# A change to a kernel

A Trainium2 kernel in raw Bass. Each change is traced through the code before it is run; then its result is given, and at the end why.

## The inputs

From the reference program:

~~~python
D_MODEL = 1024
BATCH = 1
SEQ = 1024
DEPTH = 1
GRID_W = 64
CTX_LEN = 256
A_HEAD_DIM = 64
A_HEADS = D_MODEL // A_HEAD_DIM
A_WIDTH = A_HEADS * A_HEAD_DIM
A_DECAY_LORA = 64
A_ICLR_LORA = 64
A_CONV = 3
R_QK_DIM = 256
R_HEADS = D_MODEL // R_QK_DIM
R_V_DIM = 2 * R_QK_DIM
R_QK_WIDTH = R_HEADS * R_QK_DIM
R_V_WIDTH = R_HEADS * R_V_DIM
R_CHUNK = 128
ROPE_BASE = 10000.0
NORM_EPS = 1e-6
A_GN_EPS = 64e-5
R_GN_EPS = 1e-5
L2_EPS = 1e-12
IN_SIZES = (3 * A_WIDTH, A_WIDTH, 2 * A_DECAY_LORA, 2 * A_ICLR_LORA,
            R_QK_WIDTH, R_QK_WIDTH, R_V_WIDTH, R_V_WIDTH, D_MODEL, D_MODEL)
N_IN = sum(IN_SIZES)
_first_inputs = first_inputs
_narrow_inputs = first_inputs
MIX_WIDTH = D_MODEL
ATTN_HEADS = 4
QK_HEAD_DIM = 64
V_HEAD_DIM = 2 * QK_HEAD_DIM
ATTN_WIDTH = ATTN_HEADS * V_HEAD_DIM
QK_WIDTH = ATTN_HEADS * 2 * QK_HEAD_DIM
ROT_DIM = QK_HEAD_DIM // 4
ROPE_THETA = 500000.0
QBLOCK = 128
RNN_WIDTH = MIX_WIDTH - ATTN_WIDTH
RNN_HEADS = 8
RNN_CONV_WIDTH = 4
def setup_inputs(seed=0):
    out = dict(first_inputs(seed))
    for name, value in second_inputs(seed + 1).items():
        if name != "x":
            out[name + "_2"] = value
    return out
def setup_inputs(seed=0):
    import zlib
    import numpy as np
    out = dict(_drawn_inputs(seed))
    spreads = {}
    factors = {}
    for name, (base, spread) in spreads.items():
        noise = np.random.default_rng([zlib.crc32(name.encode()), seed]).standard_normal(out[name].shape)
        drawn = base * np.exp(spread * noise) if base else spread * noise
        out[name] = jnp.asarray(drawn.astype(out[name].dtype))
    for name, factor in factors.items():
        out[name] = (out[name] * factor).astype(out[name].dtype)
    return out
~~~

## The kernel

This version passes the check below. Parts that the changes do not touch are left out, as marked.

~~~python
from contextlib import ExitStack
import numpy as np
import concourse.bass as bass
from concourse import mybir
F32 = mybir.dt.float32
F32R = mybir.dt.float32r
I32 = mybir.dt.int32
ALU = mybir.AluOpType
ACT = mybir.ActivationFunctionType
AX = mybir.AxisListType
P = 128
D = 1024
T = 1024
# ... lines 14 to 21 left out
PARAMS = [("norm_w", 8), ("ada_b", 24), ("c", 8), ("c_ctx", 8), ("conv_r", 24), ("conv_k", 24), ("conv_v", 24),
          ("w0", 16), ("a0", 16), ("k_k", 8), ("k_a", 8), ("r_k", 8), ("a_ln_w", 8), ("a_ln_b", 8),
          ("r_ln_w", 16), ("r_ln_b", 16), ("final_w", 8),
          ("norm1_w", 8), ("q_w", 1), ("k_w", 1), ("lam", 4), ("subln", 1), ("conv_rnn_w", 16), ("conv_rnn_b", 4),
          ("b_a", 4), ("b_x", 4), ("lru", 4), ("rnn_w", 4), ("norm2_w", 8), ("conv_f_w", 144), ("conv_f_b", 48),
          ("r_decay", 8)]
COL = {}
_n = 0
for _name, _w in PARAMS:
    COL[_name] = _n
# ... lines 32 to 34 left out
class Steps:
    def __init__(self, eng, sem, it=0, per=0, base=0):
        self.eng, self.sem, self.it, self.per, self.base, self.n = eng, sem, it, per, base, 0
    def done(self, ins):
        self.n += 1
        ins.then_inc(self.sem, 1)
        return ins
    def wait(self, back=0):
        self.eng.wait_ge(self.sem, self.it * self.per + (self.base + self.n - back))
def rep(ap, n):
    return ap.unsqueeze(1).to_broadcast([ap.shape[0], n, ap.shape[1]])
def loop(eng, rounds, body):
    if rounds == 1:
        body(0)
    else:
        with eng.Fori(0, rounds) as i:
            body(i)
class Ring:
    def __init__(self, nc, ctx):
        self.nc, self.uses = nc, 0
        sem = lambda n: ctx.enter_context(nc.semaphore(n))
# ... lines 56 to 69 left out
    def load(self, eng, src, i, per, l, split=False):
        if split:
            eng.wait_ge(self.cut, i * per + (self.split_base + l + 1))
        else:
            eng.wait_ge(self.free, i * per + (self.base - self.split_base + l + 1))
        b = (self.base + l) % NBUF
        eng.dma_start(self.buf[:, b], src).then_inc(self.full[b], 16)
    def landed(self, eng, i, per, l):
        n = self.base + l
        eng.wait_ge(self.full[n % NBUF], i * (16 * per // NBUF) + 16 * (n // NBUF + 1))
# ... lines 80 to 90 left out
    def split_first(self, eng, scalar):
# ... lines 92 to 94 left out
        if scalar:
            self.landed(eng, 0, 0, 0)
            self.nc.scalar.activation(hi, raw, ACT.Copy).then_inc(self.hi_done, 1)
        else:
            eng.wait_ge(self.hi_done, n + 1)
# ... lines 100 to 105 left out
        done = self.hi_part if k != self.order[-1] else self.hi_done
# ... lines 107 to 151 left out
def norm_inputs(nc, G, ring, xT, ada_w, w_first, u, uhl):
    MS, MT, CA, SP, SQ = 16, 24, 2 * HALF, TA // 2, TA // 4
    with ExitStack() as ctx:
        sb = lambda n, s: ctx.enter_context(nc.sbuf_tensor(n, s, F32))
        sem = lambda n: ctx.enter_context(nc.semaphore(n))
        par, ones, mod, eps, cst = G["par"], G["ones"], G["mod"], G["eps"], G["cst"]
# ... lines 158 to 172 left out
        conds = par[:, COL["c"]:COL["c"] + 16].rearrange("p (a b) -> p a b", a=2)
        with nc.Block() as block:
# ... lines 175 to 247 left out
            def _(dve):
# ... lines 249 to 260 left out
                b0, w0 = COL["ada_b"], COL["norm_w"]
# ... lines 262 to 300 left out
def project(nc, G, ring, u, uhl, w_in, w_rv, w_lora, proj, v_tok, X):
# ... lines 302 to 338 left out
    with ExitStack() as ctx:
        sb = lambda n, s: ctx.enter_context(nc.sbuf_tensor("pr_" + n, s, F32))
        sem = lambda n: ctx.enter_context(nc.semaphore("pr_" + n))
        par, epsv, cst = G["par"], G["eps"], G["cst"]
        K = lambda n: cst[:, CST[n] * P:(CST[n] + 1) * P]
        PC = lambda n, i: par[:, COL[n] + i:COL[n] + i + 1]
# ... lines 345 to 355 left out
        by = lambda t: t.rearrange("p (a b) -> p a b", b=P)
# ... lines 357 to 374 left out
        was = lambda e, eng, n, q: M[e].wait(eng, 0, f"{n}.{q}")
# ... lines 376 to 378 left out
        with nc.Block() as block:
            @block.sync
            def _(sp):
                def load(l):
                    ring.load(sp, w_in[l] if l < NF else w_rv[l - NF], 0, 0, l, split=True)
                def store(j):
                    l, m, c, w = jobs[j]
                    sp.wait_ge(taken[who[j]], nth[j])
                    if l < NF:
                        dst = proj[tile_of(j), :, c:c + w]
                    else:
                        dst = v_tok[(l - NF) // 2, m * P:(m + 1) * P, (l - NF) % 2 * CH:((l - NF) % 2 + 1) * CH]
                    sp.dma_start(dst, stage[:, j % NS, 0:w]).then_inc(stored[j % NS], 16)
# ... lines 392 to 429 left out
                for j in range(NJ + 1):
                    if j < NJ and first[jobs[j][0]] == j and jobs[j][0] + 2 < NF + NV:
                        load(jobs[j][0] + 2)
                    if j and kinds[j - 1] != "lora":
                        store(j - 1)
# ... lines 435 to 621 left out
            def _(dve):
# ... lines 623 to 643 left out
                def tap(n, e, k, name):
                    i, part = UNITS[n]
                    w = PARTS[part][1]
                    dst = {"k": k_, "v": v_, "r": r_}[e][:, 0:w]
                    ins = V.scalar_tensor_tensor(dst, raw[part][:, "kvr".index(e), k:k + w], PC(f"conv_{e}", i + 8 * k), dst, ALU.mult, ALU.add)
                    did("dve", ins, n, name)
# ... lines 650 to 681 left out
                def portion(n, p):
# ... lines 683 to 685 left out
                    if p == 1:
                        was("act", dve, n, "tk")
                        tap(n, "k", 1, "ck1")
                        was("dve", dve, n, "ck1")
                        tap(n, "k", 2, "ck")
                        was("act", dve, n, "tv")
                        tap(n, "v", 1, "cv1")
                        was("dve", dve, n, "cv1")
                        tap(n, "v", 2, "cv")
                    elif p == 2 and x_part:
                        was("act", dve, n, "tr")
                        tap(n, "r", 1, "cr1")
                        was("dve", dve, n, "cr1")
                        tap(n, "r", 2, "cr")
# ... lines 700 to 729 left out
                a, b = COL["r_k"], COL["r_ln_b"] + 16
# ... lines 731 to 734 left out
                for y, q in ((0, "w0"), (1, "a0")):
                    V.tensor_scalar(der[:, y], par[:, COL[q]:COL[q] + 16], 0.5, None, ALU.mult).then_inc(der_ready, 1)
                V.tensor_scalar(der[:, 2, 0:8], par[:, COL["k_a"]:COL["k_a"] + 8], 0.5, None, ALU.mult).then_inc(der_ready, 1)
                V.tensor_scalar(der[:, 2, 8:16], par[:, COL["k_a"]:COL["k_a"] + 8], -0.5, 1.0, ALU.mult, ALU.add).then_inc(der_ready, 1)
                V.tensor_scalar(der[:, 3, 0:8], par[:, COL["k_a"]:COL["k_a"] + 8], -1.0, 2.0, ALU.mult, ALU.add).then_inc(der_ready, 1)
# ... lines 740 to 747 left out
class Marks:
    def __init__(self, nc, ctx, name, names):
        self.sem = ctx.enter_context(nc.semaphore(name)) if ctx is not None else nc.alloc_semaphore(name)
# ... lines 751 to 758 left out
    def done(self, ins, name):
        assert self.names[self.n % len(self.names)] == name, (self.names[self.n % len(self.names)], name)
        self.n += 1
        ins.then_inc(self.sem, 1)
    def wait(self, eng, i, name):
        eng.wait_ge(self.sem, i * len(self.names) + self.at[name])
# ... lines 765 to 784 left out
def rwkv(nc, G, proj, Xd, oa, v_tok, rope):
    with nc.cleanup_on_exit(), ExitStack() as ctx:
        sb = lambda n, s, d=F32: ctx.enter_context(nc.sbuf_tensor("b_" + n, s, d))
        sem = lambda n: nc.alloc_semaphore("b_" + n)
        cst, par = G["cst"], G["par"]
        K = lambda n: cst[:, CST[n] * P:(CST[n] + 1) * P]
        PC = lambda n, i: par[:, COL[n] + i:COL[n] + i + 1]
# ... lines 792 to 796 left out
        Vv = [even["V"], sb("V", [P, TA])[:]]
# ... lines 798 to 855 left out
        before = lambda i, n: (i, n - 1) if n else (i - 1, 4)
        after = lambda i, n: ((i, n + 1) if n < 4 else (i + 1, 0)) if (i, n) != UNITS_B[-1] else None
# ... lines 858 to 862 left out
        with nc.Block() as block:
            @block.sync
            def _(sp):
# ... lines 866 to 888 left out
                def store(i):
                    pool_t.wait(sp, i, "o4")
                    sp.dma_start(oa[i], o[i % 2][:]).then_inc(stored, 16)
# ... lines 892 to 900 left out
                for i in range(HP):
# ... lines 902 to 905 left out
                    for n in range(1, 5):
# ... lines 907 to 911 left out
                        if n == 3 and i:
                            store(i - 1)
# ... lines 914 to 1302 left out
                    dve_t.done(V.tensor_tensor(t, t, osq[:], ALU.mult), "on")
# ... lines 1304 to 1437 left out
def retention(nc, G, ring, proj, v_tok, rope, oa, orr, w_next):
    NH = R_HEADS
    BWD = [9, 8, 7, 6, 5, 4, 3, 2, 1]
    with nc.cleanup_on_exit(), ExitStack() as ctx:
        sb = lambda n, s: ctx.enter_context(nc.sbuf_tensor("c_" + n, s, F32))
        sem = lambda n: nc.alloc_semaphore("c_" + n)
        cst, par, epsv = G["cst"], G["par"], G["eps"]
# ... lines 1445 to 1455 left out
        on = sb("on", [P, 2, HALF])
        og = sb("og", [P, 2, 4, P])
        gr = sb("gr", [P, 2, 4, HALF])
        sm = sb("sm", [P, 2, P])
# ... lines 1460 to 1472 left out
        s_done, sm_done, o_done, added, bn_done, ba_done, root, rec, nm_done, on_done, tr_done, og_done, out_done, stored = (
            sem(n) for n in ("s", "sm", "o", "add", "bn", "ba", "root", "rec", "nm", "on", "tr", "og", "out", "stored"))
# ... lines 1475 to 1481 left out
        with nc.Block() as block:
# ... lines 1483 to 1536 left out
            def _(act):
                A = nc.scalar.activation
                A(lg[:].rearrange("p a b -> p (a b)"), par[:, COL["r_decay"]:COL["r_decay"] + 8], ACT.Exp).then_inc(lg_exp, 1)
# ... lines 1540 to 1562 left out
                def feature(i, t):
# ... lines 1564 to 1566 left out
                    for f in range(4):
                        c = 4 * i + f
                        ins = A(og[:, t % 2, f], ps[:, 6, f * P:(f + 1) * P], ACT.Identity,
                                scale=par[:, COL["r_ln_w"] + c:COL["r_ln_w"] + c + 1], bias=par[:, COL["r_ln_b"] + c:COL["r_ln_b"] + c + 1])
# ... lines 1571 to 1600 left out
            def _(pe):
# ... lines 1602 to 1662 left out
                def o(i, t):
# ... lines 1664 to 1671 left out
                    mmul(dst, sm[:, t % 2], v[t], start=True, stop=False)
# ... lines 1673 to 1710 left out
            def _(dve):
# ... lines 1712 to 1772 left out
                def scored(i, t):
# ... lines 1774 to 1777 left out
                    V.tensor_tensor(sm[:, t % 2], ps[:, 2 + t % 2, 0:P], DT[:, i], ALU.mult).then_inc(sm_done, 1)
# ... lines 1779 to 1789 left out
                def invert(i, t):
                    dve.wait_ge(root, at(i, t))
                    V.reciprocal(rs[:, t % 2:t % 2 + 1], rs[:, t % 2:t % 2 + 1]).then_inc(rec, 1)
# ... lines 1793 to 1834 left out
class Cut:
# ... lines 1836 to 1843 left out
    def wait(self, eng, tiles):
        eng.wait_ge(self.lo_ready, self.base + tiles)
HK = 4
A_HEADS = 4
RT = 4
LRU_PAD = 3
# ... lines 1850 to 1863 left out
def mix(nc, G, ring, oa, orr, w_a, w_r, w_o, gates, xT, w2, w_v2, a1, qk, v, xg, x2, rope, table, mask, mask_dram):
# ... lines 1865 to 1867 left out
    with ExitStack() as ctx:
        sem = lambda n: ctx.enter_context(nc.semaphore(f"mx_{n}"))
        sb = lambda n, s, d=F32: ctx.enter_context(nc.sbuf_tensor(f"mx_{n}", s, d))
        par, mod, ones, epsv = G["par"], G["mod"], G["ones"], G["eps"]
# ... lines 1872 to 1878 left out
        xr = xg[:, 0:RT * (LRU_PAD + T)].rearrange("p (k t) -> p k t", k=RT)
        gr = xg[:, RT * (LRU_PAD + T):].rearrange("p (k t) -> p k t", k=RT)
# ... lines 1881 to 1902 left out
        place = lambda j: (qk[:, j // 2] if j < 16 else xr[:, j // 2 - 8, LRU_PAD:] if j < 24 else gr[:, j // 2 - 12])[:, (j % 2) * HALF:(j % 2 + 1) * HALF]
        weight = lambda p: w_a[2 * p:2 * p + 2] if p < 2 else w_r[2 * (p - 2):2 * (p - 2) + 2] if p < MP else w_o[2 * (p - MP):2 * (p - MP) + 2]
        gate_part = {1: 0, MP - 1: 1}
        with nc.Block() as block:
# ... lines 1907 to 1923 left out
            def _(pool):
# ... lines 1925 to 1933 left out
                for k in range(KT):
# ... lines 1935 to 1940 left out
                    if k == 3:
                        pool.wait_ge(stored, 16 * KT)
                        nc.gpsimd.memset(xr[:, :, 0:LRU_PAD], 0.0).then_inc(padded, 1)
                pool.wait_ge(padded, 1)
                pool.wait_ge(table_in, 32)
            def source(eng, p, k):
                n = HK * p + k
                if p >= MP:
                    if eng is not None:
                        eng.wait_ge(gated, KT + n - HK * MP + 1)
                    return merged[:, n - HK * MP]
                if eng is not None:
                    eng.wait_ge(raw_in[n % 2], 16 * (n // 2 + 1))
# ... lines 1954 to 2121 left out
            def _(dve):
# ... lines 2123 to 2128 left out
                def turn_head(k, last):
                    x = qk[:, k]
                    if not last:
                        dve.wait_ge(h_root, k + 1)
                        dve.wait_ge(cleared, 2)
                        w = qw[:] if k < 4 else par[:, COL["k_w"]:COL["k_w"] + 1]
# ... lines 2135 to 2145 left out
                f0, n0 = COL["final_w"], COL["norm1_w"]
# ... lines 2147 to 2160 left out
                            if p:
                                dve.wait_ge(taken, j - 15)
                            if p == MP and m == 0 and h == 0:
                                dve.wait_ge(init_in, 16 * KT)
                            if p in (0, 2):
                                ins = V.tensor_copy(dst[:, m, cols], ps[:, j % NB])
                            elif p < MP:
                                ins = V.tensor_tensor(dst[:, m, cols], ps[:, j % NB], dst[:, m, cols], ALU.add)
                            else:
                                ins = V.scalar_tensor_tensor(dst[:, m, cols], ps[:, j % NB], mod[:, 16 + m, 0:1], dst[:, m, cols], ALU.mult, ALU.add)
                            ins.then_inc(taken, 1)
                        if p in gate_part:
                            n = KT * gate_part[p] + m
                            dve.wait_ge(sg_in[n % 2], 16 * (n // 2 + 1))
                            dve.wait_ge(taken, j + 1)
                            ins = V.tensor_tensor(dst[:, m], dst[:, m], sg[:, n % 2], ALU.mult)
                            if gate_part[p]:
                                ins.then_inc(mul, 1)
                                dve.wait_ge(mul, m + 1)
                                ins = V.tensor_tensor(merged[:, m], merged[:, m], dst[:, m], ALU.add)
                            ins.then_inc(gated, 1)
                        if m % 4 == 0:
                            ring.split_lo(dve, 2 * p + m // 4 + 1)
                        if p < LAST:
                            if m % 2 == 0:
                                lo(p + 1, m // 2)
                        else:
                            weigh(m)
                            if m:
                                lo_y(m - 1)
                lo_y(KT - 1)
                ring.split_lo(dve, 2 * RP + 1)
                dve.wait_ge(root, 3)
                dve.wait_ge(spread, 2)
                for h in range(2):
                    cols = slice(h * HALF, (h + 1) * HALF)
                    ins = V.scalar_tensor_tensor(s_row[:, cols], ps[:, 6 + h], 1.0 / D, r_row[:, cols], ALU.mult, ALU.mult)
                ins.then_inc(stat, 1)
                dve.wait_ge(stat, 1)
                V.tensor_tensor(s_row, s_row, r_row, ALU.mult).then_inc(stat, 1)
                dve.wait_ge(root, 5)
                V.tensor_tensor(s_row, s_row, r_row, ALU.mult).then_inc(s_ready, 1)
                dve.wait_ge(s_ready, 1)
                for j in range(32):
                    if j == 16:
                        dve.wait_ge(stored, 16 * KT)
                    dve.wait_ge(made, N1 + j + 1)
                    V.tensor_tensor(place(j), ps[:, (N1 + j) % NB], s_row[:, (j % 2) * HALF:(j % 2 + 1) * HALF], ALU.mult).then_inc(taken, 1)
                    if j and j % 4 == 0:
                        ring.split_lo(dve, 2 * RP + j // 4 + 1)
                    if 6 <= j < 10:
                        for k in (2 * j - 12, 2 * j - 11):
                            V.scalar_tensor_tensor(other[:, k], other[:, k], par[:, f0 + k:f0 + k + 1], r_row, ALU.mult, ALU.mult).then_inc(x2_ready, 1)
                    if j == 5:
                        V.memset(swap, 0.0).then_inc(cleared, 1)
                        V.tensor_scalar(qw[:], par[:, COL["q_w"]:COL["q_w"] + 1], -(64 ** -0.5), None, ALU.mult).then_inc(cleared, 1)
                    if j == 8:
                        dve.wait_ge(spread, 3)
                        V.tensor_copy(tk[:], ps[:, 7, 0:8]).then_inc(stat, 1)
                    if 12 <= j < 28:
                        turn_head((j - 12) // 2, j % 2)
                ring.split_lo(dve, 2 * RP + 9)
                dve.wait_ge(h_done, KT)
                dve.wait_ge(taken, N1 + 32)
        cut.base += HK * RP + KT
        ring.end(2 * RP + 10, split=True)
def heads_kept(ring):
    return ring.buf[:, (ring.base + 1) % NBUF].rearrange("p k c -> p (k c)").rearrange("p (a t) -> p a t", a=2)
def attend(nc, G, ring, qk, v, mask, w_a, w_x, xr, gr, cat, w_next):
    LAM0 = 0.8 - 0.6
    with nc.cleanup_on_exit(), ExitStack() as ctx:
# ... lines 2232 to 2238 stand in the diff
        id_r, mask_r = sb("id_r", [P, P], F32R), sb("mask_r", [P, P], F32R)
        raw, sq = sb("raw", [P, 2, 8, P]), sb("sq", [P, 8, P])
        ms, fac, sub_w = sb("ms", [P, 8]), sb("fac", [P, 8]), sb("sub_w", [P, 1])
        out = heads_kept(ring)
# ... lines 2243 to 2249 stand in the diff
        K = lambda n: G["cst"][:, CST[n] * P:(CST[n] + 1) * P]
        units = [(h, t) for h in range(A_HEADS) for t in range(T // P)]
        NU = len(units)
        lam_s, lam_e, scores, nb_ready, exp_ready, diff, turned, aT_ready, made, taken, lstep, rounded = (
            sem(m) for m in ("lam_s", "lam_e", "scores", "nb", "exp", "diff", "turned", "aT", "made", "taken", "lstep", "rounded"))
        squared, meaned, log_ready, root, scaled, flipped, head_out = (
            sem(m) for m in ("sq", "mean", "log", "root", "scaled", "flipped", "out"))
        w_in, e_ready, l_ready, hb_ready, cstep, conv = (sem(m) for m in ("w", "e", "l", "hb", "cstep", "conv"))
        gate_a, gate_x, th_a, th_x, ex, ex2, tn, u_ready, m_ready, rt, scan, y_ready = (
            sem(m) for m in ("gate_a", "gate_x", "th_a", "th_x", "ex", "ex2", "tn", "u", "m", "rt", "scan", "y"))
        y_stored, head_stored = ([sem(f"{n}{b}") for b in range(2)] for n in ("y_stored", "stored"))
        S = ps[:, 0:4].rearrange("p (c b) f -> p c (b f)", c=2)
        TR = ps[:, 4:6].rearrange("p a f -> p (a f)")
        warm = ctx.enter_context(nc.sbuf_tensor("at_warm", [P, 1], F32))
        flat_at = lambda h, x: ps[:, 4 + x] if h + 1 == A_HEADS else ps[:, 1 + 2 * x]
        with nc.Block() as block:
            @block.sync
            def _(sp):
                sp.dma_start(wg[:, 0], w_a).then_inc(w_in, 16)
                sp.dma_start(wg[:, 1], w_x).then_inc(w_in, 16)
                ring.load(sp, w_next[0], 0, 0, 0, split=True)
                for k in range(RT):
                    sp.wait_ge(y_ready, k + 1)
                    sp.dma_start(cat[:, 4 + k], y[:, k % 2]).then_inc(y_stored[k % 2], 16)
                for b in range(2):
# ... lines 2275 to 2283 stand in the diff
            def _(pe):
                pe.wait_ge(lstep, 1)
                nc.tensor.matmul(ps[:, 7, 0:2], K("heads64"), lp[:], start=True, stop=True).then_inc(lam_s, 1)
                pe.wait_ge(rounded, 2)
                def sc(n):
                    h, t = units[n]
                    w = (t + 1) * P
                    if n >= 1:
                        pe.wait_ge(exp_ready, 2 * n)
                    if t == 4:
                        pe.wait_ge(th_x, h + 1)
                    for b in range(0, w, HALF):
                        for c in range(2):
                            r = slice(64 * c, 64 * c + 64)
                            nc.tensor.matmul(S[:, c, b:min(w, b + HALF)], qk[r, h, t * P:(t + 1) * P],
                                             qk[r, 4 + h, b:min(w, b + HALF)], start=True, stop=b + HALF < w)
                    for c in range(2):
                        nc.tensor.matmul(S[:, c, t * P:w], id_r[:], mask_r[:], start=False, stop=True).then_inc(scores, 1)
                def tr(n):
                    h, t = units[n]
                    pe.wait_ge(diff, n + 1)
                    if n >= 1:
                        pe.wait_ge(aT_ready, n)
                    for b in range(t + 1):
                        mm = nc.tensor.transpose(TR[:, b * P:(b + 1) * P], p[:, n % 2, 0, b * P:(b + 1) * P], K("ident"))
                    mm.then_inc(turned, 1)
                def av(n):
                    h, t = units[n]
                    pe.wait_ge(aT_ready, n + 1)
                    if n >= 2:
                        pe.wait_ge(taken, n - 1)
                    else:
                        pe.wait_ge(lam_e, 1)
                    for b in range(t + 1):
                        mm = nc.tensor.matmul(ps[:, 6 + n % 2, 0:P], aT[:, n % 2, b], v[:, b, h * P:(h + 1) * P], start=b == 0, stop=b == t)
# ... lines 2319 to 2325 stand in the diff
                            pe.wait_ge(w_in, 32)
                        else:
                            pe.wait_ge(exp_ready, 16 * k)
                    else:
                        pe.wait_ge(th_a, k + 1)
                    for half in range(2):
                        mm = nc.tensor.matmul(ps[:, 1 + 2 * half], wg[:, x, k], xc[k % 2][:, half * HALF:(half + 1) * HALF], start=True, stop=True)
                    mm.then_inc(gate_x if x else gate_a, 1)
                def flip(h):
                    pe.wait_ge(scaled, h + 1)
                    for t in range(8):
                        mm = nc.tensor.transpose(flat_at(h, t // 4)[:, t % 4 * P:(t % 4 + 1) * P], raw[:, h % 2, t], K("ident"))
                    mm.then_inc(flipped, 1)
                for n in range(NU):
                    h, t = units[n]
                    sc(n)
                    if t == 1:
                        gates(h, 0)
                    if t == 2:
                        gates(h, 1)
# ... lines 2346 to 2357 stand in the diff
                flip(A_HEADS - 1)
            @block.scalar
            def _(act):
                A = nc.scalar.activation
                act.wait_ge(lam_s, 1)
                A(lam[:, 0:2], ps[:, 7, 0:2], ACT.Exp).then_inc(lam_e, 1)
                act.wait_ge(hb_ready, 1)
                A(l0[:, 1], l0[:, 0], ACT.Exp, scale=-1.0).then_inc(e_ready, 1)
                act.wait_ge(e_ready, 1)
# ... lines 2367 to 2378 stand in the diff
                    if n >= 2:
                        act.wait_ge(made, n - 1)
                    A(aT[:, n % 2].rearrange("p a b -> p (a b)")[:, 0:w], TR[:, 0:w], ACT.Copy).then_inc(aT_ready, 1)
                def take(n):
                    h, t = units[n]
                    act.wait_ge(made, n + 1)
                    if t == 0 and h >= 2:
                        act.wait_ge(flipped, h - 1)
                    A(raw[:, h % 2, t], ps[:, 6 + n % 2, 0:P], ACT.Copy).then_inc(taken, 1)
                def square(h):
                    act.wait_ge(taken, 8 * h + 8)
                    if h:
                        act.wait_ge(meaned, h)
                    A(sq[:], raw[:, h % 2], ACT.Square).then_inc(squared, 1)
                def norm(h):
                    act.wait_ge(meaned, h + 1)
                    A(fac[:], ms[:], ACT.Ln, bias=G["eps"][:, 0:1]).then_inc(log_ready, 1)
                    act.wait_ge(log_ready, h + 1)
                    A(fac[:], fac[:], ACT.Exp, scale=-0.5).then_inc(root, 1)
                def end(h):
                    act.wait_ge(flipped, h + 1)
                    if h >= 2:
                        act.wait_ge(head_stored[h % 2], 16 * (h // 2))
                    A(out[:, h % 2, 0:HALF], flat_at(h, 0), ACT.Copy, scale=sub_w[:])
                    A(out[:, h % 2, HALF:T], flat_at(h, 1), ACT.Copy, scale=sub_w[:]).then_inc(head_out, 1)
                def open_a(k):
                    act.wait_ge(gate_a, k + 1)
                    if k:
                        act.wait_ge(tn, k)
                    A(ra[:, 0:HALF], ps[:, 1], ACT.Tanh, scale=0.5, bias=hb[:, 0, k:k + 1])
                    A(ra[:, HALF:T], ps[:, 3], ACT.Tanh, scale=0.5, bias=hb[:, 0, k:k + 1]).then_inc(th_a, 1)
                def open_x(k):
                    act.wait_ge(gate_x, k + 1)
                    if k:
                        act.wait_ge(scan, k)
                    A(ix[:, 0:HALF], ps[:, 1], ACT.Tanh, scale=0.5, bias=hb[:, 1, k:k + 1])
                    A(ix[:, HALF:T], ps[:, 3], ACT.Tanh, scale=0.5, bias=hb[:, 1, k:k + 1]).then_inc(th_x, 1)
                def decay(k):
                    act.wait_ge(th_a, k + 1)
                    if k:
                        act.wait_ge(scan, k)
                    A(aa[:], ra[:], ACT.Exp, scale=hb[:, 2, k:k + 1], bias=hb[:, 2, k:k + 1]).then_inc(ex, 1)
                def decay2(k):
                    if k:
                        act.wait_ge(m_ready, k)
                    A(a2[:], ra[:], ACT.Exp, scale=hb[:, 3, k:k + 1], bias=hb[:, 3, k:k + 1]).then_inc(ex2, 1)
                def bend(k):
                    if k:
                        act.wait_ge(u_ready, 2 * k)
                    A(tt[:], ra[:], ACT.Tanh, scale=l1[:, k:k + 1], bias=l1[:, k:k + 1]).then_inc(tn, 1)
                def rise(k):
                    act.wait_ge(m_ready, k + 1)
                    A(tt[:], tt[:], ACT.Sqrt, scale=0.25).then_inc(rt, 1)
                for n in range(NU):
                    h, t = units[n]
                    exp(n, 0)
                    exp(n, 1)
                    if n >= 1:
                        turn_out(n - 1)
                    if n >= 2:
                        take(n - 2)
                    if t == 0 and h >= 2:
                        end(h - 2)
                    if t == 1:
                        open_a(h)
                        if h:
                            square(h - 1)
                    if t == 2:
                        open_x(h)
                        decay(h)
                    if t == 3:
                        decay2(h)
                        bend(h)
                    if t == 4 and h:
                        norm(h - 1)
                    if t == 5:
                        rise(h)
                A(warm[:], G["eps"][:, 0:1], ACT.Ln)
                turn_out(NU - 1)
                take(NU - 2)
                take(NU - 1)
                square(A_HEADS - 1)
                end(A_HEADS - 2)
                norm(A_HEADS - 1)
                end(A_HEADS - 1)
            @block.vector
            def _(dve):
                V = nc.vector
                c0 = COL["lam"]
                s = Steps(dve, lstep)
                s.done(V.tensor_tensor(lp[:], par[:, c0:c0 + 4:2], par[:, c0 + 1:c0 + 4:2], ALU.mult))
                V.tensor_copy(id_r[:], K("ident")).then_inc(rounded, 1)
                V.tensor_copy(mask_r[:], mask).then_inc(rounded, 1)
                lru = par[:, COL["lru"]:COL["lru"] + RT]
                s.done(V.tensor_scalar(l1[:], lru, -1.0, None, ALU.mult))
                s.done(V.tensor_scalar(hb[:, 0], par[:, COL["b_a"]:COL["b_a"] + RT], 0.5, None, ALU.mult))
                s.done(V.tensor_scalar(hb[:, 1], par[:, COL["b_x"]:COL["b_x"] + RT], 0.5, None, ALU.mult))
                s.done(V.tensor_scalar(sub_w[:], par[:, COL["subln"]:COL["subln"] + 1], 1.0 - LAM0, None, ALU.mult))
                s.wait()
                V.tensor_tensor(l0[:, 0], l1[:], lru, ALU.max).then_inc(hb_ready, 1)
                s.done(V.tensor_scalar(l1[:], l1[:], 0.0, None, ALU.max))
                dve.wait_ge(lam_e, 1)
                s.done(V.tensor_tensor(lam[:, 2:3], lam[:, 1:2], lam[:, 0:1], ALU.subtract))
                s.wait()
                s.done(V.tensor_scalar(lam[:, 3:4], lam[:, 2:3], -LAM0, None, ALU.add))
                dve.wait_ge(l_ready, 1)
                s.done(V.tensor_tensor(l1[:], l1[:], l0[:, 1], ALU.add))
                s.wait()
                s.done(V.tensor_scalar(hb[:, 2], l1[:], -4.0, None, ALU.mult))
                s.done(V.tensor_scalar(hb[:, 3], l1[:], -8.0, None, ALU.mult))
                s.done(V.tensor_scalar(l1[:], l1[:], 4.0, None, ALU.mult))
                s.wait()
                dve.nop().then_inc(hb_ready, 1)
                def peak(n, c):
                    w = (units[n][1] + 1) * P
                    dve.wait_ge(scores, 2 * n + c + 1)
                    if n >= 2 and c == 0:
                        dve.wait_ge(exp_ready, 2 * n - 2)
                    V.tensor_reduce(nb[:, n % 2, c:c + 1], S[:, c, 0:w], AX.X, ALU.min).then_inc(nb_ready, 1)
                def soft(n):
                    h, t = units[n]
# ... lines 2500 to 2517 stand in the diff
                    V.scalar_tensor_tensor(ms[:], ms[:], 1.0 / P, r0[:, h % 2], ALU.mult, ALU.mult).then_inc(meaned, 1)
                def scale(h):
                    dve.wait_ge(root, h + 1)
# ... lines 2521 to 2540 stand in the diff
                    dve.wait_ge(ex2, k + 1)
                    V.scalar_tensor_tensor(tt[:], a2[:], 1.0, tt[:], ALU.add, ALU.mult).then_inc(m_ready, 1)
                def enter(k):
                    dve.wait_ge(rt, k + 1)
                    dve.wait_ge(u_ready, 2 * k + 1)
                    V.tensor_tensor(ix[:], ix[:], tt[:], ALU.mult).then_inc(u_ready, 1)
                def run(k):
                    dve.wait_ge(u_ready, 2 * k + 2)
                    dve.wait_ge(ex, k + 1)
                    V.tensor_tensor_scan(xc[k % 2][:], aa[:], ix[:], 0.0, ALU.mult, ALU.add).then_inc(scan, 1)
                def leave(k):
                    dve.wait_ge(scan, k + 1)
                    if k >= 2:
                        dve.wait_ge(y_stored[k % 2], 16 * (k // 2))
                    V.tensor_tensor(y[:, k % 2], xc[k % 2][:], gr[:, k], ALU.mult).then_inc(y_ready, 1)
                for n in range(NU):
                    h, t = units[n]
                    if n >= 1:
                        soft(n - 1)
                    peak(n, 0)
# ... lines 2561 to 2567 stand in the diff
                        admit(h)
                    if t == 4:
                        spare(h)
                    if t == 5 and h:
                        scale(h - 1)
                    if t == 6:
                        enter(h)
                    if t == 7:
# ... lines 2576 to 2583 stand in the diff
                scale(A_HEADS - 1)
                dve.wait_ge(y_ready, RT)
FT = 24
PADF = 2
def out_up(nc, G, ring, cat, w_o, x2, w_up, w_down, xb, ff, out):
    NB, RP, DP = 6, 2, FT // HK
    LAST = RP - 1
    N_UP = 2 * FT
    NS = HK * RP + KT
    with ExitStack() as ctx:
        sem = lambda n: ctx.enter_context(nc.semaphore(f"ou_{n}"))
        sb = lambda n, s, d=F32: ctx.enter_context(nc.sbuf_tensor(f"ou_{n}", s, d))
        par, epsv = G["par"], G["eps"]
        ident = G["cst"][:, CST["ident"] * P:(CST["ident"] + 1) * P]
        raw = G["area"](4096, 2, T)
        kept, ORDER = heads_kept(ring), [2, 3, 0, 1]
        a0, ext = sb("a0", [P, 2, HK, T], F32R), sb("ext", [P, 2, HK, T], F32R)
        s_row, side = G["area"](4096 + 2 * T, T), G["area"](4096 + 3 * T, T)
        sq, sums, r_sums, part = raw, raw[:, 0, 0:HALF], side[:, 0:HALF], side[:, HALF:T]
        raw_in = [sem("in0"), sem("in1")]
        init_in, made, taken = sem("init"), sem("made"), sem("taken")
        squared, summed, root, spread, s_ready = (sem(n) for n in ("sq", "summed", "root", "spread", "s_row"))
        r_sq, r_summed, r_root, r_spread, r_ready, step2 = (sem(n) for n in ("r_sq", "r_summed", "r_root", "r_spread", "r_row", "step2"))
        up_made, up_taken, padded, step, convolved, gelu, done = (
            sem(m) for m in ("up_made", "up_taken", "padded", "step", "convolved", "gelu", "done"))
        stored = [sem("stored0"), sem("stored1")]
        d_in, d_made, d_taken, d_stored = [sem("d_in0"), sem("d_in1")], sem("d_made"), sem("d_taken"), sem("d_stored")
        ps = ctx.enter_context(nc.psum_tensor("ou_ps", [P, 8, HALF], F32))
        cut = G["cut"]
        ring.place(ctx, split=True, buf=False)
        ring.in_parts(ORDER)
        with ExitStack() as early:
            a1 = early.enter_context(nc.sbuf_tensor("ou_a1", [P, 2, HK, T], F32R))
        a = [a0, a1]
        up_in, gc, vc = sb("up_in", [P, 2, PADF + T]), sb("gc", [P, 2, T]), sb("vc", [P, 2, T])
        hp = lambda x, k: a[0][:, x, k] if k < HK else ext[:, x, k - HK]
        n2, rw = COL["norm2_w"], COL["rnn_w"]
        two = lambda n: ps[:, 2 * ((n + 1) % 3):2 * ((n + 1) % 3) + 2].rearrange("p a b -> p (a b)")
        with nc.Block() as block:
            @block.sync
            def _(sp):
                for k in range(2):
                    sp.dma_start(raw[:, k % 2], cat[:, k]).then_inc(raw_in[k % 2], 16)
                sp.dma_start(xb[:], x2).then_inc(init_in, 16)
                cut.wait(sp, 2)
                ring.load(sp, w_o[1], 0, 0, 1, split=True)
                for k in range(HK, 2 * HK):
                    cut.wait(sp, k - 1)
                    if k >= HK + 2:
                        sp.wait_ge(r_sq, k - HK - 1)
                    sp.dma_start(raw[:, k % 2], cat[:, k]).then_inc(raw_in[k % 2], 16)
                for l in range(2, 4):
                    ring.load(sp, w_o[l], 0, 0, l, split=True)
                for l in range(FT):
                    ring.load(sp, w_up[l], 0, 0, 2 * RP + l, split=True)
                for n in range(FT):
                    if n == 0:
                        sp.wait_ge(summed, KT)
                    if n >= 2:
                        cut.wait(sp, NS + n - 1)
                    sp.wait_ge(stored[n % 2], 16 * (n // 2 + 1))
                    sp.dma_start(raw[:, n % 2], ff[n]).then_inc(d_in[n % 2], 16)
                    if n == 1 or n % 4 == 3 and n > 3:
                        for g in range(2):
                            ring.load(sp, w_down[n // 4 * 2 + g], 0, 0, 2 * RP + FT + n // 4 * 2 + g, split=True)
            @block.gpsimd
            def _(pool):
                pool.wait_ge(up_made, 1)
                nc.gpsimd.memset(up_in[:, :, 0:PADF], 0.0).then_inc(padded, 1)
                pool.wait_ge(padded, 1)
                for m in range(KT):
                    pool.wait_ge(d_taken, 16 * (DP - 1) + 2 * m + 2)
# ... lines 2656 to 2658 left out
            def source_d(eng, n):
                if eng is not None:
                    eng.wait_ge(d_in[n % 2], 16 * (n // 2 + 1))
                return raw[:, n % 2]
            def source(eng, n):
                if 2 <= n < HK:
                    return kept[:, n - 2]
                if eng is not None:
                    eng.wait_ge(raw_in[n % 2], 16 if n < 2 else 16 * (n // 2))
                return raw[:, n % 2]
            @block.scalar
            def _(act):
# ... lines 2671 to 2707 left out
                for l in range(FT):
                    if l:
                        ring.split_hi(act, 2 * RP + l + 1)
                    act.wait_ge(convolved, 2 * l + 1)
# ... lines 2712 to 2840 left out
            def _(dve):
# ... lines 2842 to 2881 left out
                def shape(l, m, n, dst, col, bias):
# ... lines 2883 to 2889 left out
                    V.scalar_tensor_tensor(dst, up_in[:, m, 2:2 + T], col(2), dst, ALU.mult, ALU.add).then_inc(convolved, 1)
                def multiply(l):
                    dve.wait_ge(gelu, l + 1)
                    dve.wait_ge(convolved, 2 * l + 2)
                    V.tensor_tensor(vc[:, l % 2], gc[:, l % 2], vc[:, l % 2], ALU.mult).then_inc(done, 1)
                for l in range(FT):
                    for m in range(2):
                        n = 2 * l + m
                        dst = gc[:, l % 2] if m == 0 else vc[:, l % 2]
                        col = lambda j: par[:, l + COL["conv_f_w"] + 2 * FT * j + FT * m:][:, 0:1]
                        bias = par[:, l + COL["conv_f_b"] + FT * m:][:, 0:1]
                        dve.wait_ge(up_made, n + 1)
                        if n >= 2:
                            dve.wait_ge(convolved, n - 1)
# ... lines 2904 to 2934 left out
def build(nc, din, out):
    with ExitStack() as ctx:
        sb = lambda n, s: ctx.enter_context(nc.sbuf_tensor(n, s, F32))
        G = {"par": sb("par", [P, N_PAR]), "ones": sb("ones", [P, P]), "mod": sb("mod", [P, 24, 2]),
             "eps": sb("eps", [P, 8]), "cst": sb("cst", [P, len(CST) * P]), "par_dram": din["par"], "cst_dram": din["cst"]}
# ... lines 2940 to 2955 left out
        G["u_ready"], G["cst_in"] = ctx.enter_context(nc.semaphore("u_ready")), ctx.enter_context(nc.semaphore("cst_in"))
# ... lines 2957 to 2971 left out
        with ExitStack() as c1:
# ... lines 2973 to 2976 left out
            xg = sb("xg", [P, RT * (LRU_PAD + T) + RT * T])
# ... lines 2978 to 2981 left out
            xr = xg[:, 0:RT * (LRU_PAD + T)].rearrange("p (k t) -> p k t", k=RT)
            gr = xg[:, RT * (LRU_PAD + T):].rearrange("p (k t) -> p k t", k=RT)
            attend(nc, G, ring, qk, v, mask, din["w_gate_a"], din["w_gate_x"], xr, gr, cat_dram, din["w_out_2"])
# ... lines 2985 to 2987 left out
def layouts(z):
# ... lines 2989 to 2999 left out
    conv = np.asarray(z["a_conv"])[0]
    tok = np.concatenate([np.asarray(z["x"])[0], np.asarray(z["ctx"])[0]], axis=0)
    vec = {"norm_w": z["norm_w"], "ada_b": z["ada_b"], "c": z["c"], "c_ctx": z["c_ctx"],
           "conv_r": conv[:, :D], "conv_k": conv[:, D:2 * D], "conv_v": conv[:, 2 * D:],
# ... lines 3004 to 3007 left out
           "lam": np.concatenate([np.tile(np.asarray(z[n])[0], 2) for n in ("lambda_q1_2", "lambda_k1_2", "lambda_q2_2", "lambda_k2_2")]),
           "subln": z["subln_w_2"], "conv_rnn_w": z["conv_rnn_w_2"], "conv_rnn_b": z["conv_rnn_b_2"],
# ... lines 3010 to 3012 left out
    par = np.concatenate([rows(vec[n]) for n, _ in PARAMS], axis=1)
    w2 = np.asarray(z["w_in_2"])[0]
    up = np.asarray(z["w_up_2"])[0].reshape(D, 2, FT, P).transpose(0, 2, 1, 3).reshape(D, 2 * FT * P)
    def diagonal(g):
        out = np.zeros((RT, P, P), np.float32)
# ... lines 3018 to 3049 left out
~~~

## The check

Each version is built for the chip and then run in the instruction-level simulator with its race detector on. The run must end, and the outputs must be finite and agree with the reference within bounds. A version can fail by a data race, a semaphore race, a deadlock, NaN or inf, wrong values, a read of memory that it has not written, or a refusal by the build. The simulator fills memory that was never written with NaN and refuses most reads of bytes that still belong to an earlier tile.

## Change 1, to the kernel above

~~~diff
--- before.py
+++ after.py
@@ -2232,7 +2232,7 @@
         sem = lambda m: nc.alloc_semaphore(f"at_{m}")
         sb = lambda n, s, d=F32: ctx.enter_context(nc.sbuf_tensor("at_" + n, s, d))
         p, aT = sb("p", [P, 2, 2, T]), sb("aT", [P, 2, T // P, P])
-        nb, sm, rc = sb("nb", [P, 2, 2]), sb("sm", [P, 2, 2]), sb("rc", [P, 2, 2])
+        nb, sm, rc = sb("nb", [P, 2, 2]), sb("sm", [P, 2, 8, 2]), sb("rc", [P, 2])
         ratio = sb("ratio", [P, 2])
         r0 = sb("r0", [P, 2, 8])
         lp, lam = sb("lp", [P, 2]), sb("lam", [P, 4])
@@ -2243,7 +2243,9 @@
         wg = sb("wg", [P, 2, RT, P])
         xc = [sb(f"xc{b}", [P, T]) for b in range(2)]
         ra, ix, aa, a2, tt = (sb(n, [P, T]) for n in ("ra", "ix", "aa", "a2", "tt"))
-        y = sb("y", [P, 2, T])
+        y, term, tstep = sb("y", [P, 2, T]), sb("term", [P, T]), sem("tstep")
+        pstep, pconv = sem("pstep"), sem("pconv")
+        convolved = lambda eng, k: eng.wait_ge(pconv, k) if k else eng.wait_ge(conv, 1)
         hb, l0, l1 = sb("hb", [P, 4, RT]), sb("l0", [P, 2, RT]), sb("l1", [P, RT])
         ps = ctx.enter_context(nc.psum_tensor("at_ps", [P, 8, HALF], F32))
         par = G["par"]
@@ -2275,9 +2277,29 @@
                     sp.wait_ge(y_stored[b], 8 * RT)
             @block.gpsimd
             def _(pool):
-                for h in range(2):
+                def tap(k, j):
+                    wc = par[:, COL["conv_rnn_w"] + 4 * j + k:COL["conv_rnn_w"] + 4 * j + k + 1]
+                    b = COL["conv_rnn_b"] + k
+                    x = xc[k % 2]
+                    if j == 0:
+                        if k >= 2:
+                            pool.wait_ge(y_ready, k - 1)
+                        nc.gpsimd.tensor_scalar(x[:], xr[:, k, 0:T], wc, par[:, b:b + 1], ALU.mult, ALU.add).then_inc(pstep, 1)
+                    else:
+                        pool.wait_ge(pstep, 3 * (k - 1) + j)
+                        nc.gpsimd.tensor_scalar(term[:], xr[:, k, j:j + T], wc, None, ALU.mult).then_inc(tstep, 1)
+                        pool.wait_ge(tstep, 3 * (k - 1) + j)
+                        nc.gpsimd.tensor_tensor(x[:], x[:], term[:], ALU.add).then_inc(pconv if j == 3 else pstep, 1)
+                def store(h):
                     pool.wait_ge(head_out, h + 1)
                     pool.dma_start(cat[:, h], out[:, h]).then_inc(head_stored[h], 16)
+                for k in (1, 2):
+                    for j in range(4):
+                        tap(k, j)
+                store(0)
+                for j in range(4):
+                    tap(3, j)
+                store(1)
                 for h in range(2):
                     pool.wait_ge(head_stored[h], 16)
             @block.tensor
@@ -2319,7 +2341,7 @@
                     mm.then_inc(made, 1)
                 def gates(k, x):
                     if x == 0:
-                        pe.wait_ge(conv, k + 1)
+                        convolved(pe, k)
                         if k >= 2:
                             pe.wait_ge(head_out, k - 1)
                         if k == 0:
@@ -2346,12 +2368,12 @@
                     if t == 0 and h >= 2:
                         pe.wait_ge(exp_ready, 2 * n)
                         flip(h - 2)
+                    if n >= 2:
+                        av(n - 2)
                     if n >= 1:
                         tr(n - 1)
-                    if n >= 2:
-                        av(n - 2)
+                av(NU - 2)
                 tr(NU - 1)
-                av(NU - 2)
                 pe.wait_ge(exp_ready, 2 * NU)
                 flip(A_HEADS - 2)
                 av(NU - 1)
@@ -2367,12 +2389,15 @@
                 A(l0[:, 1], l0[:, 1], ACT.Ln, bias=1.0).then_inc(l_ready, 1)
                 act.wait_ge(hb_ready, 2)
                 def exp(n, c):
-                    w = (units[n][1] + 1) * P
+                    h, t = units[n]
+                    w = (t + 1) * P
                     act.wait_ge(nb_ready, 2 * n + c + 1)
+                    if h >= 2 and t == 0 and c == 0:
+                        act.wait_ge(meaned, h - 1)
                     if n >= 2 and c == 0:
                         act.wait_ge(turned, n - 1)
                     A(p[:, n % 2, c, 0:w], S[:, c, 0:w], ACT.Exp, scale=-1.0, bias=nb[:, n % 2, c:c + 1],
-                      accum_out=sm[:, n % 2, c:c + 1]).then_inc(exp_ready, 1)
+                      accum_out=sm[:, h % 2, t, c:c + 1]).then_inc(exp_ready, 1)
                 def turn_out(n):
                     w = (units[n][1] + 1) * P
                     act.wait_ge(turned, n + 1)
@@ -2500,18 +2525,16 @@
                     w = (t + 1) * P
                     b = n % 2
                     dve.wait_ge(exp_ready, 2 * n + 2)
-                    s.done(V.reciprocal(rc[:, b], sm[:, b]))
+                    s.done(V.reciprocal(rc[:, b:b + 1], sm[:, h % 2, t, 1:2]))
                     s.wait()
-                    if t == 0 and h >= 2:
-                        dve.wait_ge(meaned, h - 1)
-                    s.done(V.tensor_copy(r0[:, h % 2, t:t + 1], rc[:, b, 0:1]))
-                    s.done(V.scalar_tensor_tensor(ratio[:, b:b + 1], sm[:, b, 0:1], lam[:, 3:4], rc[:, b, 1:2], ALU.mult, ALU.mult))
+                    s.done(V.scalar_tensor_tensor(ratio[:, b:b + 1], sm[:, h % 2, t, 0:1], lam[:, 3:4], rc[:, b:b + 1], ALU.mult, ALU.mult))
                     s.wait()
                     V.scalar_tensor_tensor(p[:, b, 0, 0:w], p[:, b, 1, 0:w], ratio[:, b:b + 1], p[:, b, 0, 0:w],
                                            ALU.mult, ALU.add).then_inc(diff, 1)
                 def mean(h):
                     dve.wait_ge(squared, h + 1)
                     s.done(V.tensor_reduce(ms[:], sq[:], AX.X, ALU.add))
+                    s.done(V.reciprocal(r0[:, h % 2], sm[:, h % 2, :, 0]))
                     s.wait()
                     s.done(V.tensor_tensor(ms[:], ms[:], r0[:, h % 2], ALU.mult))
                     s.wait()
@@ -2521,20 +2544,19 @@
                     s.done(V.tensor_tensor(fac[:], fac[:], r0[:, h % 2], ALU.mult))
                     s.wait()
                     V.tensor_tensor(raw[:, h % 2], raw[:, h % 2], fac[:].unsqueeze(2).to_broadcast([P, 8, P]), ALU.mult).then_inc(scaled, 1)
-                def tap(k, j):
+                def tap(j):
+                    k = 0
                     wc = par[:, COL["conv_rnn_w"] + 4 * j + k:COL["conv_rnn_w"] + 4 * j + k + 1]
                     b = COL["conv_rnn_b"] + k
                     x = xc[k % 2]
                     if j == 0:
-                        if k >= 2:
-                            dve.wait_ge(y_ready, k - 1)
                         V.tensor_scalar(x[:], xr[:, k, 0:T], wc, par[:, b:b + 1], ALU.mult, ALU.add).then_inc(cstep, 1)
                     else:
                         dve.wait_ge(cstep, 3 * k + j)
                         V.scalar_tensor_tensor(x[:], xr[:, k, j:j + T], wc, x[:], ALU.mult, ALU.add).then_inc(conv if j == 3 else cstep, 1)
                 def admit(k):
                     dve.wait_ge(th_x, k + 1)
-                    dve.wait_ge(conv, k + 1)
+                    convolved(dve, k)
                     V.scalar_tensor_tensor(ix[:], ix[:], 1.0, xc[k % 2][:], ALU.add, ALU.mult).then_inc(u_ready, 1)
                 def spare(k):
                     dve.wait_ge(tn, k + 1)
@@ -2561,7 +2583,7 @@
                     peak(n, 1)
                     if n == 0:
                         for j in range(4):
-                            tap(0, j)
+                            tap(j)
                     if t == 2 and h:
                         mean(h - 1)
                     if t == 3:
@@ -2576,8 +2598,6 @@
                         run(h)
                     if t == 0 and h:
                         leave(h - 1)
-                    if t >= 4 and h + 1 < RT:
-                        tap(h + 1, t - 4)
                 soft(NU - 1)
                 leave(RT - 1)
                 mean(A_HEADS - 1)
~~~

### Trace

1. The diff, hunk by hunk.
 - `sm` grows from `[P,2,2]` to `[P,2,8,2]`; `rc` shrinks to `[P,2]`.
 - New: `term` `[P,T]`, semaphores `tstep`, `pstep`, `pconv`, and the helper `convolved`.
 - Pool gains `tap` for k=1,2,3, with stores between them.
 - `gates` waits through `convolved`.
 - PE issues `av(n-2)` before `tr(n-1)`, and the tail is reordered.
 - `exp` writes `sm[:, h % 2, t, c]` and waits on `meaned`.
 - `soft` inverts only column 1; `mean` inverts the head's column 0 into `r0`.
 - DVE `tap` serves only k=0, `admit` uses `convolved`, and the later DVE taps go.

2. Space and names. `term` adds 4096 bytes, `sm` adds 112 and `rc` drops 8, so growth is 4200 bytes per partition. The widths of `ring.buf`, `cst` and the outer areas are in omitted lines, so no total can be formed. `sem` and `sb` are defined at the top of the first hunk, before the new line uses them. The names `at_tstep`, `at_pstep`, `at_pconv` and `at_term` clash with no printed name. Three more semaphores are a small addition to those listed.

3. Pool legality. `nc.gpsimd.tensor_scalar` takes SBUF fp32 input and `[P,1]` SBUF scalars; `tensor_tensor` takes two SBUF inputs. No operand is in PSUM, which the Trainium skill forbids to GpSimd. All operands start at partition 0 and keep their partitions, so each core touches only its own 16.

4. Do the Pool counts match?
 - k=1: j=0 takes `pstep` to 1. j=1 waits 1, takes `tstep` to 1, waits 1, then `pstep` 2. j=2 waits 2, `tstep` 2, `pstep` 3. j=3 waits 3, `tstep` 3, `pconv` 1.
 - k=2: j=0 gives `pstep` 4; the waits are 4, 5, 6; `tstep` goes 4, 5, 6; `pconv` 2.
 - k=3: `pstep` 7, waits 7, 8, 9; `tstep` 7, 8, 9; `pconv` 3.
 `convolved(eng, k)` wants `pconv` k, or `conv` 1 for k=0, which DVE's `tap(3)` raises. Every semaphore has one incrementing engine, and the numbers agree.

5. Can `term` be overwritten while being read? Inside one k, the next product waits `pstep` from the add that read `term`. Across k, `tap(1,3)` reads `term` and raises `pconv`, which Pool does not wait for. `tap(2,1)` writes `term` after waiting `pstep` 4, raised by `tap(2,0)`, a later Pool instruction. The skill gives each Q7 core as strict FIFO, and an instruction completes only when all eight cores are done. Completion of `tap(2,0)` therefore means that each core has finished `tap(1,3)`, whose partitions are the same. The order holds through that wait.

6. Is `xc` safe?
 - `tap(1,0)` writes xc1, which nobody used before in this phase; `xr` is only read here.
 - `tap(2,0)` rewrites xc0 after `y_ready` 1, which `leave(0)` raises. That follows `scan`, `u_ready` and `th_x`, so PE's `gates(0,·)` reads and DVE's `admit(0)` are behind it.
 - `tap(3,0)` waits `y_ready` 2 for xc1 in the same way.
 - The consumers `gates(k,0)` and `admit(k)` wait `pconv` k, raised by the final add.
 The wait removed from DVE reappears on Pool.

7. Could Pool's queue order deadlock?
 - `tap(2,·)` needs `leave(0)`, at DVE n=8.
 - `store(0)` needs `head_out` 1, from `end(0)` at ACT n=16.
 - `tap(3,0)` needs `leave(1)`, at n=16.
 - `gates(3,0)` runs at n=25 and needs `pconv` 3.
 - `end(0)` needs `flip(0)` at PE n=16, which needs `scaled` 1 from DVE n=13.
 - `gates(2,0)` at n=17 needs `pconv` 2, which depends only on n=8 work.
 - `store(1)` needs `end(1)`, n=24; `end(2)` after the loop waits `head_stored[0]` 16, already issued by then.
 Every arrow points back to earlier trips, so there is no cycle.

8. PE reorder, middle trip n=10. `sc(10)` waits `exp_ready` 20. `av(8)` waits `aT_ready` 9, from `turn_out(8)` at ACT n=9, fed by `tr(8)` at PE n=9; it also waits `taken` 7, from `take(6)` at ACT n=8. Then `tr(9)` waits `diff` 10 and `aT_ready` 9. ACT's `turn_out(9)` waits `turned` 10 and `made` 8, and `take(8)` waits `made` 9. At n=2, `av(0)` waits `aT_ready` 1 and `lam_e`. No wait reaches forward.

9. PE tail. Trip n=31 runs `av(29)` and `tr(30)`; then come `av(30)`, `tr(31)`, `flip(2)`, `av(31)`. `av(30)` waits `aT_ready` 31, from `turn_out(30)` at ACT n=31, which has `tr(30)`; it waits `taken` 29 from `take(28)` at n=30. `turn_out(31)` waits `made` 30, from `av(29)`. `av(31)` waits `taken` 30: `take(29)` at ACT n=31. `av` uses banks 6 and 7, `tr` banks 4 and 5, `flip(2)` banks 1 and 3. An `av` bank is reused only after `taken`, and TR only after `aT_ready`, so banks stay apart.

10. Does `sm` survive until `mean`? Head h writes half h%2, one pair per t. `mean(h)` runs at t=2 of head h+1, after `soft` has waited for every exp of head h, so all eight of `sm[:, h % 2, :, 0]` are written. Head h+2 rewrites that half; `exp` at t=0, c=0 there waits `meaned` h+1. For n=16 that is `meaned` 1 from DVE n=10; for n=24 it is 2 from n=18. ACT FIFO carries the other writes behind it. The `soft` reads of the old head precede `mean` on DVE and are closed by `s.wait()`. No race, and no cycle.

11. Values and same-engine hazards. In `soft`, the reciprocal of `sm[...,1:2]` goes to `rc[:, b:b+1]`, `s.wait()`, then ratio = sm0 · lam · rc: the same product as before. In `mean`, the reduce and the new reciprocal both count in `s`, and the following `s.wait()` covers both before `ms` times `r0`. `r0` is `[P,8]`, as is the strided input. The former `r0` reader, `scale(h-2)`, ran at t=5 of head h-1, with a wait after its read. `ratio[b]` is rewritten in `soft(n)` after `exp(n)`, which waits `turned` n-1, itself after `diff` n-1. The k=0 DVE taps wait `cstep` 1, 2, 3, as raised. Splitting the multiply-add into two fp32 steps changes at most rounding.

12. Weighing. The riskiest new access is the reuse of `term` from k to k+1 without its own semaphore; `pool.wait_ge(pstep, 3 * (k - 1) + j)` closes it through in-order Pool cores. The rewrite of a half of `sm` is closed by `act.wait_ge(meaned, h - 1)`. What remains open is a space total that cannot be formed, with 4200 bytes of growth. The forecast is that the version passes.

Verdict before the run: it passes the check (chance of passing: 84 in 100).

### Result

The version passed the check. It also gave the right result on a Trainium2 chip.

## Why change 1 passed

A near version failed with a semaphore race:

~~~text
SemaphoreRace: DVE (I-39019) waits for semaphore $220 at_cstep >= 1, which can be met by Pool (I-37824) (incremented it to 1) and also by DVE (I-39017) (incremented it to 2): on hardware the wait may pass after either.
~~~

From that version to this one:

~~~diff
--- before.py
+++ after.py
@@ -2245,4 +2245,6 @@
         ra, ix, aa, a2, tt = (sb(n, [P, T]) for n in ("ra", "ix", "aa", "a2", "tt"))
         y, term, tstep = sb("y", [P, 2, T]), sb("term", [P, T]), sem("tstep")
+        pstep, pconv = sem("pstep"), sem("pconv")
+        convolved = lambda eng, k: eng.wait_ge(pconv, k) if k else eng.wait_ge(conv, 1)
         hb, l0, l1 = sb("hb", [P, 4, RT]), sb("l0", [P, 2, RT]), sb("l1", [P, RT])
         ps = ctx.enter_context(nc.psum_tensor("at_ps", [P, 8, HALF], F32))
@@ -2283,10 +2285,10 @@
                         if k >= 2:
                             pool.wait_ge(y_ready, k - 1)
-                        nc.gpsimd.tensor_scalar(x[:], xr[:, k, 0:T], wc, par[:, b:b + 1], ALU.mult, ALU.add).then_inc(cstep, 1)
+                        nc.gpsimd.tensor_scalar(x[:], xr[:, k, 0:T], wc, par[:, b:b + 1], ALU.mult, ALU.add).then_inc(pstep, 1)
                     else:
-                        pool.wait_ge(cstep, 3 * k + j)
+                        pool.wait_ge(pstep, 3 * (k - 1) + j)
                         nc.gpsimd.tensor_scalar(term[:], xr[:, k, j:j + T], wc, None, ALU.mult).then_inc(tstep, 1)
                         pool.wait_ge(tstep, 3 * (k - 1) + j)
-                        nc.gpsimd.tensor_tensor(x[:], x[:], term[:], ALU.add).then_inc(conv if j == 3 else cstep, 1)
+                        nc.gpsimd.tensor_tensor(x[:], x[:], term[:], ALU.add).then_inc(pconv if j == 3 else pstep, 1)
                 def store(h):
                     pool.wait_ge(head_out, h + 1)
@@ -2340,5 +2342,5 @@
                 def gates(k, x):
                     if x == 0:
-                        pe.wait_ge(conv, k + 1)
+                        convolved(pe, k)
                         if k >= 2:
                             pe.wait_ge(head_out, k - 1)
@@ -2555,5 +2557,5 @@
                 def admit(k):
                     dve.wait_ge(th_x, k + 1)
-                    dve.wait_ge(conv, k + 1)
+                    convolved(dve, k)
                     V.scalar_tensor_tensor(ix[:], ix[:], 1.0, xc[k % 2][:], ALU.add, ALU.mult).then_inc(u_ready, 1)
                 def spare(k):
~~~

The easiest place to break was the first link of the convolution. Pool's `tap(1,0)` has no wait in front of it, because `if k >= 2:` skips `y_ready`, so it can finish before or after DVE's `tap(0)`.

In the near version both engines counted on `cstep`: Pool's j=0 ended in `.then_inc(cstep, 1)`, as does DVE's. The message shows DVE I-39019 waiting for `at_cstep >= 1`, which Pool I-37824 or DVE I-39017 can meet. Likely these are DVE's wait before j=1, Pool's `tap(1,0)` and DVE's j=0. Passing on Pool's increment would let j=1 read xc0 before j=0 has written it. That outcome on a chip was not run.

The passing version gives Pool `pstep` and `pconv`. `cstep` and `conv` are then raised by DVE alone. Pool waits `3 * (k - 1) + j`, which is 1..3, 4..6 and 7..9, matching its own increments. Consumers go through `convolved`: `conv` 1 for k=0, `pconv` k otherwise. In the kernel before change 1 all taps ran on DVE, so `cstep` already had one producer.

The deciding rule is the message's: a wait must not be reachable by an increment that it does not count and that is ordered neither after the wait nor after the increments that it counts.

The trace in hindsight. Step 4 decided it, with "Every semaphore has one incrementing engine"; recounted, `pstep`, `tstep` and `pconv` agree with their waits.

A false step is step 7: "Every arrow points back to earlier trips". `flip(0)` on PE and `end(0)` on ACT, by its own list, are both in trip n=16. The absence of a cycle still holds, since `flip(0)` needs `scaled` 1 from n=13 and exponentials of earlier trips.

Step 2 rested on left-out buffer widths; the pass settles that the 4200 added bytes fit. It also settles for the checker the reuse of `term` in step 5 and the `sm` halves in step 10. The trace ranked `term` riskiest, whereas the near version broke at the sharing of `cstep`.

To carry over. When part of a chain of steps moves to another engine, check whether the semaphore that it counted on still has unordered increments from the old engine, and where the moved part gets a semaphore of its own, recount each wait's offset against the new engine's increments alone.
